# A change to a kernel

A Trainium2 kernel in Tile for eight cores. Each change is traced through the code before it is run; then its result is given, and at the end why.

## The inputs

From the reference program:

~~~python
D_MODEL = 2048
BATCH = 1
SEQ = 256
DEPTH = 2
CHUNK = 64
RMS_EPS = 1e-6
A_HEAD_DIM = 64
A_HEADS = (D_MODEL // 2) // A_HEAD_DIM
A_KV_HEADS = A_HEADS // 4
A_Q_PER_KV = A_HEADS // A_KV_HEADS
A_WIDTH = A_HEADS * A_HEAD_DIM
A_KV_WIDTH = A_KV_HEADS * A_HEAD_DIM
WINDOW = 128
WIN_CHUNKS = WINDOW // CHUNK
BAND = WIN_CHUNKS * CHUNK
GMLP_BLOCK = 128
B_GROUP_DIM = 128
B_GROUPS = (D_MODEL // 2) // B_GROUP_DIM
B_WIDTH = B_GROUPS * B_GROUP_DIM
HYB_IN_WIDTH = A_WIDTH + 2 * A_KV_WIDTH + 2 * B_WIDTH
HYB_MIX_WIDTH = A_WIDTH + B_WIDTH
C_HEAD_DIM = 128
C_HEADS = D_MODEL // C_HEAD_DIM
C_WIDTH = C_HEADS * C_HEAD_DIM
SB_QBLOCK = 128
FFN_HIDDEN = ((8 * D_MODEL // 3 + 255) // 256) * 256
N_EVEN = (DEPTH + 1) // 2
N_ODD = DEPTH // 2
kernel_name = "hybrid_swa_gmlp_stickbreaking_encoder"
_drawn_inputs = setup_float32
def setup_float32(seed: int = 0) -> dict:
    key = jax.random.key(0)
    ks = jax.random.split(key, 20)
    nrm = lambda k, shape, scale: jax.random.normal(k, shape, jnp.float32) * scale
    return {
        "x": nrm(ks[0], (BATCH, SEQ, D_MODEL), 1.0),
        "mixer_norm_w": 1.0 + nrm(ks[1], (DEPTH, D_MODEL), 0.02),
        "ffn_norm_w": 1.0 + nrm(ks[2], (DEPTH, D_MODEL), 0.02),
        "w_ffn_gate": nrm(ks[3], (DEPTH, D_MODEL, FFN_HIDDEN), D_MODEL ** -0.5),
        "w_ffn_up": nrm(ks[4], (DEPTH, D_MODEL, FFN_HIDDEN), D_MODEL ** -0.5),
        "w_ffn_down": nrm(ks[5], (DEPTH, FFN_HIDDEN, D_MODEL), FFN_HIDDEN ** -0.5),
        "hyb_w_in": nrm(ks[6], (N_EVEN, D_MODEL, HYB_IN_WIDTH), D_MODEL ** -0.5),
        "hyb_q_norm_w": 1.0 + nrm(ks[7], (N_EVEN, A_HEAD_DIM), 0.02),
        "hyb_k_norm_w": 1.0 + nrm(ks[8], (N_EVEN, A_HEAD_DIM), 0.02),
        "hyb_sinks": nrm(ks[9], (N_EVEN, A_HEADS), 0.5),
        "hyb_gate_norm_w": 1.0 + nrm(ks[10], (N_EVEN, B_GROUPS, B_GROUP_DIM), 0.02),
        "hyb_w_spatial": nrm(ks[11], (N_EVEN, B_GROUPS, GMLP_BLOCK, GMLP_BLOCK), GMLP_BLOCK ** -0.5),
        "hyb_b_spatial": 1.0 + nrm(ks[12], (N_EVEN, B_GROUPS, GMLP_BLOCK), 0.02),
        "hyb_w_out": nrm(ks[13], (N_EVEN, HYB_MIX_WIDTH, D_MODEL), HYB_MIX_WIDTH ** -0.5),
        "sb_w_qkv": nrm(ks[14], (N_ODD, D_MODEL, 3 * C_WIDTH), D_MODEL ** -0.5),
        "sb_w_out": nrm(ks[15], (N_ODD, C_WIDTH, D_MODEL), C_WIDTH ** -0.5),
    }
def setup_float32(seed=0):
    import zlib
    import numpy as np
    out = dict(_drawn_inputs(seed))
    spreads = {}
    factors = {'mixer_norm_w': 2.754,
     'ffn_norm_w': 3.141,
     'hyb_q_norm_w': 8.0,
     'hyb_k_norm_w': 8.0,
     'hyb_sinks': 7.168,
     'hyb_gate_norm_w': 7.041,
     'hyb_b_spatial': 6.128}
    for name, (base, spread) in spreads.items():
        noise = np.random.default_rng([zlib.crc32(name.encode()), seed]).standard_normal(out[name].shape)
        drawn = base * np.exp(spread * noise) if base else spread * noise
        out[name] = __import__('jax').numpy.asarray(drawn.astype(out[name].dtype))
    for name, factor in factors.items():
        out[name] = (out[name] * factor).astype(out[name].dtype)
    return out
def setup_inputs():
    return {k: jnp.asarray(v).astype(jnp.bfloat16) for k, v in setup_float32(0).items()}
~~~

## The kernel

This version passes the check below. Parts that the changes do not touch are left out, as marked.

~~~python
import numpy as np
import ml_dtypes
from concourse import mybir
import concourse.bass as bass
from concourse.replica_groups import get_hbm_peer
BF = mybir.dt.bfloat16
F32 = mybir.dt.float32
ACT = mybir.ActivationFunctionType
ALU = mybir.AluOpType
AX = mybir.AxisListType
GROUPS = [list(range(8))]
EPS = 1e-6
def input_shard_spec():
    ax = ("core_a", "core_b", "hbm")
    mix = ("hbm", "core_a", "core_b")
    return {
        "x": (None, None, "hbm"),
        "mixer_norm_w": (None, "hbm"),
        "ffn_norm_w": (None, "hbm"),
        "hyb_w_in": (None, "hbm", None),
        "w_ffn_gate": (None, None, ax),
        "w_ffn_up": (None, None, ax),
        "w_ffn_down": (None, ax, None),
        "hyb_w_out": (None, None, mix),
        "sb_w_out": (None, None, mix),
        "hyb_sinks": (None, ax),
# ... lines 27 to 30 left out
def _tables():
    p = np.arange(128)
    ident = np.eye(128, dtype=np.float32)
    q = 128 + p[:, None]
    k = np.arange(256)[None, :]
    dc = q // 64 - k // 64
    dist = np.where((dc == 0) | (dc == 1), np.abs(q - k), 1e9)
    dist = np.concatenate([dist[:, 128:256], dist], axis=1)
    tri = np.where(p[:, None] > p[None, :], -1.0, 0.0)
    keep = np.where(p[:, None] < p[None, :], 1.0, 0.0)
    bias = np.where(p[:, None] >= p[None, :], -30000.0, 0.0)
    bc = np.concatenate([ident, dist, tri, keep, bias], axis=1).astype(ml_dtypes.bfloat16)
    h = np.arange(16)
    slopes = (-(2.0 ** (-8.0 * (h + 1) / 16))).reshape(8, 2).astype(np.float32)
    return bc, slopes
def kernel(tc, ins, outs):
    nc = tc.nc
    out = outs[0]
    x = ins["x"]
    bc_np, sl_np = _tables()
    bc_d = nc.inline_tensor(bc_np, name="bc_tab")
    sl_d = nc.inline_tensor(sl_np, name="sl_tab")
    V, A, P = nc.vector, nc.scalar, nc.tensor
    def behind(one, to):
        tc.add_manual_dep(one.ins, to.ins.name, mybir.DependencyInfo(mybir.DependencyClass.Sync, mybir.DependencyReason.DATA), reason="pace")
    hist = []
    pace = [800000]
    def load(out, in_, after=None):
        size = 2
        for d in out.shape:
            size *= d
        one = nc.sync.dma_start(out=out, in_=in_)
        held = 0
        for to, b in reversed(hist):
            if held >= pace[0]:
                behind(one, to)
                break
            held += b
        if after is not None:
            behind(one, after)
        hist.append((one, size))
        return one
    with tc.sbuf_pool(name="w", bufs=1) as wp, tc.sbuf_pool(name="t", bufs=2) as tp, \
            tc.psum_pool(name="mm", bufs=8) as mm, tc.manual_schedule():
        xg = [wp.tile([128, 8, 256], BF, name=f"xg{h}") for h in range(2)]
        xq = [wp.tile([128, 8, 256], BF, name=f"xq{h}") for h in range(2)]
        a2 = [wp.tile([128, 8, 256], BF, name=f"a2{h}") for h in range(2)]
        mx = [wp.tile([128, 8, 256], BF, name=f"mx{h}") for h in range(2)]
        ssg = [[wp.tile([128, 8, 1], F32, name=f"ssg{i}{h}") for h in range(2)] for i in range(3)]
        shared = [t[:] for t in (*xg, *xq, *a2, *mx, *ssg[0], *ssg[1], *ssg[2])]
        xn = [wp.tile([128, 2048], BF, name=f"xn{h}", tag=f"xn{h}") for h in range(2)]
        xo = wp.tile([128, 2, 256], BF, name="xo")
        wz = wp.tile([128, 16, 768], BF, name="wz", tag="wz")
        wzf = wz[:].rearrange("p k c -> p (k c)")
        win = wzf[:, 0:7168].rearrange("p (k c) -> p k c", k=8)
        wo = wzf[:, 8192:12288].rearrange("p (k c) -> p k c", k=16)
        vec = wp.tile([32, 128], BF, name="vec")
        vec2 = wp.tile([32, 128], BF, name="vec2")
        bc = wp.tile([128, 896], BF, name="bc")
        slope = wp.tile([128, 2], F32, name="slope")
        sinkb = wp.tile([128, 2], BF, name="sinkb")
        ws = wp.tile([128, 128], BF, name="ws")
        bsp = wp.tile([128, 128], BF, name="bsp")
        hT = wp.tile([128, 16, 256], BF, name="hT", tag="hT")
        gu = wp.tile([128, 16, 1408], BF, name="gu", tag="gu")
        wd = [wp.tile([128, 6, 2048], BF, name="wd0")]
        scr = wp.tile([128, 6144], F32, name="scr", tag="wd1")
        used = [0]
        def scratch(n, *dims):
            at, used[0] = used[0], used[0] + n
            if used[0] <= 6144:
                ap = scr[:, at:at + n]
            else:
                at = max(at - 6144, 0)
                used[0] = 6144 + at + n
                ap = wd[0][:, 0:5, :].rearrange("p a b -> p (a b)").bitcast(F32)[:, at:at + n]
            if len(dims) == 2:
                return ap.rearrange("p (a b) -> p a b", a=dims[0])
            if len(dims) == 3:
                return ap.rearrange("p (a b c) -> p a b c", a=dims[0], b=dims[1])
            return ap
        ident, dist = bc[:, 0:128], bc[:, 256:512]
        tri, keep, mbias = (bc[:, 512 + 128 * i:640 + 128 * i] for i in range(3))
        sync = nc.sync.dma_start
        xh = [xn[h][:, 0:1024] for h in range(2)]
        V.memset(vec[:], 0.0)
        V.memset(vec2[:], 0.0)
        sync(out=xh[0], in_=x[0, 0:128, :])
        sync(out=bc[:, 0:128], in_=bc_d[:, 0:128])
        sync(out=xh[1], in_=x[0, 128:256, :])
        aload = A.dma_start
        aload(out=vec[0:8, :], in_=ins["mixer_norm_w"][0].rearrange("(n c) -> n c", c=128))
        pid = nc.sync.partition_id()
        pair = pid // 2
        wi = ins["hyb_w_in"][0].rearrange("(k p) c -> p k c", p=128)
        def ldw(c0, n, off, k0, k1):
            one = sync(out=win[:, k0:k1, c0:c0 + n], in_=wi[:, k0:k1, bass.ds(off, n)])
            hist.append((one, 256 * n * (k1 - k0)))
        pidA = A.partition_id()
        pairA, oA = pidA // 2, (pidA + 1) % 2
        for c0, off in ((256, 1024), (320, 1280)):
            aload(out=win[:, 0:8, c0:c0 + 64], in_=wi[:, :, bass.ds(pairA * 64 + off, 64)])
        A.preload_act_table_set("natural_log_exp_and_others")
        ldw(0, 256, pair * 256, 0, 2)
        ldw(0, 256, pair * 256, 2, 4)
        ldw(0, 256, pair * 256, 4, 8)
        sync(out=sinkb[:], in_=ins["hyb_sinks"][0:1, :].to_broadcast([128, 2]))
        for k0 in range(0, 8, 4):
            ldw(384, 256, pair * 256 + 2560, k0, k0 + 4)
        for k0 in range(0, 8, 4):
            ldw(640, 256, pair * 256 + 1536, k0, k0 + 4)
        sync(out=vec2[6:7, :], in_=ins["hyb_gate_norm_w"][0])
        for r, nm in enumerate(("hyb_q_norm_w", "hyb_k_norm_w")):
            for i in range(2):
                sync(out=vec2[7 + r:8 + r, 64 * i:64 * i + 64], in_=ins[nm][0:1, :])
        sync(out=ws[:], in_=ins["hyb_w_spatial"][0, 0])
        sync(out=bsp[:], in_=ins["hyb_b_spatial"][0].to_broadcast([128, 128]))
        sync(out=xo[:], in_=x[0, :, bass.ds(pair * 256, 256)].rearrange("(h p) c -> p h c", p=128))
        def ldrows(t, src, k0, k1, **kw):
            return load(out=t[:, k0:k1, :], in_=src.rearrange("(k p) c -> p k c", p=128)[:, k0:k1, :], **kw)
        def ldgu(t, l, ks=tuple(range(0, 16, 2)), step=2, gates={}):
            for k0 in ks:
                for nm, c0, c1, d0 in (("w_ffn_gate", 0, 704, 0), ("w_ffn_up", 0, 640, 768), ("w_ffn_up", 640, 704, 704)):
                    load(out=t[:, k0:k0 + step, d0:d0 + c1 - c0],
                         in_=ins[nm][l].rearrange("(k p) c -> p k c", p=128)[:, k0:k0 + step, c0:c1],
                         after=gates.get(k0) if d0 == 0 else None)
        def ldgu_bank(t, l, b, ks=(0, 4, 8, 12), after=None):
            parts = ((("w_ffn_gate", 256 * b, 256, 256 * b), ("w_ffn_up", 256 * b, 256, 768 + 256 * b)) if b < 2 else
                     (("w_ffn_gate", 512, 192, 512), ("w_ffn_up", 640, 64, 704), ("w_ffn_up", 512, 128, 1280)))
            for k0 in ks:
                for nm, c, n, d in parts:
                    load(out=t[:, k0:k0 + 4, d:d + n], in_=ins[nm][l].rearrange("(k p) c -> p k c", p=128)[:, k0:k0 + 4, c:c + n], after=after)
        def ldd(l, after=None):
            src = ins["w_ffn_down"][l]
            for k in range(0, 5):
                ldrows(wd[l], src[0:640], k, k + 1, after=after)
            load(out=wd[l][64:128, 5, :], in_=src[640:704])
        neg1 = wp.tile([128, 128], BF, name="neg1")
# ... lines 169 to 172 left out
        onesf = wp.tile([128, 128], F32, name="onesf")
        V.memset(onesf[:], 1.0)
        one1 = onesf[:, 0:1]
        mhalf = wp.tile([128, 4], F32, name="mhalf")
        V.memset(mhalf[:], -0.5)
        eps1 = wp.tile([128, 1], F32, name="eps1")
        V.memset(eps1[:], EPS)
        cst = wp.tile([128, 1], BF, name="cst")
        V.memset(cst[:], 1.0 / 2048)
        hid = [wp.tile([128, 6, 128], BF, name=f"hid{h}") for h in range(2)]
        for h in range(2):
            V.memset(hid[h][0:64, 5, :], 0.0)
        identf = wp.tile([128, 128], F32, name="identf")
        V.tensor_copy(identf[:], ident)
        xT = [[wp.tile([128, 256], F32, name=f"xT{h}{i}") for i in range(2)] for h in range(2)]
        def bank(name, dt=F32):
            return mm.tile([128, 512 if dt == F32 else 1024], dt, name=name, tag="b")
        def two(ap, n=2):
            return ap.rearrange("p (a t) -> p a t", a=n)
        with tc.collective(replica_groups=GROUPS, sems=44, shared_outs=shared) as cc:
            pidg = nc.gpsimd.partition_id()
            gload = nc.gpsimd.dma_start
            gload(out=slope[:], in_=sl_d[bass.ds(pidg, 1), :].to_broadcast([128, 2]))
            gload(out=bc[:, 256:512], in_=bc_d[:, 256:512])
            for r, (nm, l) in enumerate((("mixer_norm_w", 1), ("ffn_norm_w", 0), ("ffn_norm_w", 1))):
                gload(out=vec2[2 * r:2 * r + 2, :], in_=ins[nm][l, bass.ds(pidg // 2 * 256, 256)].rearrange("(n c) -> n c", c=128))
            semi = iter(cc.sems)
            def bcast(dst, src, a2a=False, src_done=None):
                s = next(semi)
                if a2a:
                    inc = cc.remote_dma_broadcast_einops(dst, src, remote_sem=s, rearrange="R p S f -> S p R f")
                else:
                    inc = cc.remote_dma_broadcast_einops(dst, src, remote_sem=s, repeat="R p f -> S p R f")
                cc.wait_inc(s, inc, acquire=[dst])
                return src_done
            def piece(t, q, n=2):
                w = 2048 // n
                return t[:].rearrange("p r f -> p (r f)")[:, w * q:w * q + w].rearrange("p (r f) -> p r f", r=8)
            def kx(t, k):
                return piece(t, k % 2)[:, k // 2, :]
            def block(r):
                return r % 2 * 4 + r // 2
            def xk(t, k):
                return kx(t, 2 * (k // 2 % 4 * 2 + k // 8) + k % 2)
            ks16 = tuple(range(0, 16, 2)) + tuple(range(1, 16, 2))
            wrm = [xh[0][:, 0:512]]
            def warm(n, w=None, m=None):
                pz = bank("warm")
                for _ in range(n):
                    P.matmul(pz[:], w or ident, m or wrm[0], start=True, stop=True, skip_group_check=True)
            def mkdiag(rstd, eng=V):
                dg = tp.tile([128, 128], F32, name="dg", tag="th", bufs=8)
                eng.tensor_scalar(dg[:], identf[:], rstd, None, op0=ALU.mult)
                return dg
            def mkR(dg, nm):
                pr = bank("pr")
                P.matmul(pr[:, 0:128], onesf[:], dg[:], start=True, stop=True)
                R = wp.tile([128, 128], F32, name=nm, tag=nm)
                V.tensor_copy(R[:], pr[:, 0:128])
                return R
            warm(4, neg1[:], gu[:, 0, 0:512])
            pv = bank("pv", BF)
            vecT = wp.tile([128, 32], F32, name="vecT")
            own1, snd1 = scratch(514), scratch(514)
            snd2 = scratch(512)
            rcv1, rcv2 = (a2[h][:].rearrange("p r f -> p (r f)").bitcast(F32) for h in (1, 0))
            rcv1, rcv2 = rcv1[:, 0:514], rcv2[:, 0:512]
            qkv1, qkvs, qkvr = (t[:, 0:512].rearrange("p (h c) -> p h c", h=2) for t in (own1, snd1, rcv1))
            def swap(dst, src, src_done=None):
                s = next(semi)
                for arm in tc.SwitchCoreId([mybir.EngineType.Pool], n=128):
                    peer = get_hbm_peer(arm.pa)
                    cc.remote_dma(dst, src, remote_sem=s, pid=peer.peer_pid, routing_id=peer.peer_routing_id, dma_engine_mask=peer.peer_dma_mask)
                cc.wait_inc(s, 16, acquire=[dst])
            hTA = wp.tile([128, 3, 256], BF, name="hTA")
            hx = lambda k: hT[:, k, :] if k < 5 else hTA[:, k - 5, :]
            P.transpose(pv[:, 0:32], vec[:], bc[0:32, 0:32])
            for h in range(2):
                c = slice(128 * h, 128 * h + 128)
                pta, ptb = bank("pta", BF), bank("ptb", BF)
                for k in range(8):
                    P.transpose((pta if k < 5 else ptb)[:, 128 * k:128 * k + 128], xh[h][:, 128 * k:128 * k + 128], ident)
                if h == 0:
                    V.tensor_copy(vecT[:, 0:8], pv[:, 0:8])
                V.tensor_tensor(hT[:, 0:5, c], two(pta[:, 0:640], 5), vecT[:, 0:5].unsqueeze(2).to_broadcast([128, 5, 128]), op=ALU.mult)
                for k in range(5, 8):
                    A.activation(hTA[:, k - 5, c], ptb[:, 128 * k:128 * k + 128], ACT.Copy, scale=vecT[:, k:k + 1])
            for h in range(2):
                sqj = tp.tile([128, 1024], BF, name="sqj", tag="t2", bufs=5)
                A.activation(sqj[:], xh[h], ACT.Square, accum_out=snd1[:, 512 + h:513 + h])
            vb = wp.tile([128, 2, 2, 128], BF, name="v0")
            V.memset(vb[:], 0.0)
            nsink = wp.tile([128, 2], F32, name="nsink")
            pqs = [bank(f"pq{h}") for h in range(2)]
            for k in range(8):
                for h in range(2):
                    P.matmul(pqs[h][:, 0:384], hx(k)[:, 128 * h:128 * h + 128], win[:, k, 0:384], start=(k == 0), stop=(k == 7))
            V.tensor_copy(qkvs[:, 0, 0:128], pqs[0][:, bass.ds(oV * 128, 128)])
            A.copy(qkvs[:, 1, 0:128], pqs[1][:, bass.ds(oA * 128, 128)])
            V.tensor_copy(qkvs[:, 0, 128:256], pqs[0][:, 256:384])
            gate1 = A.copy(qkvs[:, 1, 128:256], pqs[1][:, 256:384])
            swap(rcv1, snd1)
            pw, pg, pu = bank("pw", BF), bank("pg"), bank("pu")
            S = [bank(f"S{i}") for i in range(2)]
            pt, ptk, pR = bank("ptq"), bank("ptk"), bank("pR")
            for k in range(8):
                for h in range(2):
                    P.matmul(pg[:, 256 * h:256 * h + 256], hx(k)[:, 128 * h:128 * h + 128], win[:, k, 384:640],
                             start=(k == 0 and h == 0), stop=(k == 7), skip_group_check=True)
            for k in range(8):
                for m in range(2):
                    P.matmul(pu[:, 256 * m:256 * m + 256], win[:, k, 640 + 128 * m:768 + 128 * m], hx(k),
                             start=(k == 0 and m == 0), stop=(k == 7), skip_group_check=True)
            for h in range(2):
                V.tensor_copy(qkv1[:, h, 0:128], pqs[h][:, bass.ds(hV * 128, 128)])
                V.tensor_copy(qkv1[:, h, 128:256], pqs[h][:, 256:384])
            vcol = lambda i: vecT[:, i:i + 1]
            V.tensor_scalar(nsink[:], sinkb[:], -1.0, None, op0=ALU.mult)
            dsl = wp.tile([128, 2, 2, 128], BF, name="dsl")
            for i in range(2):
                V.tensor_scalar(dsl[:, i, 0, :], ident, slope[:, i:i + 1], None, op0=ALU.mult)
                V.scalar_tensor_tensor(dsl[:, i, 1, :], ident, slope[:, i:i + 1], dsl[:, i, 0, :], op0=ALU.mult, op1=ALU.subtract)
            P.transpose(pw[:, 128:160], vec2[:], bc[0:32, 0:32])
            P.transpose(pw[:, 0:128], ws[:], ident)
            for i in range(2):
                for j in range(2):
                    P.matmul(S[i][:, 128:384], dsl[:, i, j, :], dist, start=(j == 0), stop=False, skip_group_check=True)
                    P.matmul(S[i][:, 0:128], dsl[:, i, j, :], dist[:, 128:256], start=False, stop=False, skip_group_check=True)
            pg3 = pg[:].rearrange("p (h c) -> p h c", h=2)
            A.copy(two(snd2[:, 0:256]), pg3[:, :, bass.ds(oA * 128, 128)])
            r8 = wp.tile([128, 2, 4], F32, name="r8")
            em = wp.tile([128, 2], F32, name="em")
            qs = scratch(512, 2, 256)
            qn = scratch(512, 2, 4, 64)
            sq = scratch(384, 2, 192)
            V.tensor_tensor(qs[:, :, 0:192], qkv1[:, :, 0:192], qkvr[:, :, 0:192], op=ALU.add)
            V.tensor_tensor(em[:], snd1[:, 512:514], rcv1[:, 512:514], op=ALU.add)
            V.tensor_tensor(sq, qs[:, :, 0:192], qs[:, :, 0:192], op=ALU.mult)
            V.tensor_scalar(r8[:, :, 3], em[:], 1.0 / 2048, EPS, op0=ALU.mult, op1=ALU.add)
            V.tensor_reduce(r8[:, :, 0:3], sq.rearrange("p h (a d) -> p h a d", a=3), axis=AX.X, op=ALU.add)
            V.tensor_scalar(em[:], r8[:, :, 3], EPS, None, op0=ALU.mult)
            V.scalar_tensor_tensor(r8[:, :, 0:3], r8[:, :, 0:3], 1.0 / 64, em[:].unsqueeze(2).to_broadcast([128, 2, 3]), op0=ALU.mult, op1=ALU.add)
            A.activation(r8[:], r8[:], ACT.Ln)
            A.activation(r8[:], r8[:], ACT.Exp, scale=-0.5)
            gate2 = A.copy(snd2[:, 256:512], pu[:, bass.ds(oA * 256, 256)])
            swap(rcv2, snd2)
            wsT = wp.tile([128, 128], BF, name="wsT")
            V.tensor_copy(vecT[:, 16:32], pw[:, 128:144])
            V.tensor_copy(wsT[:], pw[:, 0:128])
            wqk = wp.tile([128, 1], F32, name="wqk")
            V.tensor_scalar(wqk[:], vcol(23), vcol(24), 0.125, op0=ALU.mult, op1=ALU.mult)
            V.memset(wsT[64:128, 0:64], 0.0)
            V.tensor_tensor(qs[:, :, 192:256], qkv1[:, :, 192:256], qkvr[:, :, 192:256], op=ALU.add)
            for h in range(2):
                V.tensor_tensor(qn[:, h, 0:3, :], two(qs[:, h, 0:192], 3), r8[:, h, 0:3].unsqueeze(2).to_broadcast([128, 3, 64]), op=ALU.mult)
            V.tensor_copy(qn[:, :, 3, :], qn[:, :, 2, :])
            for i in range(2):
                for h in range(2):
                    P.transpose((pt, ptk)[i][:, 128 * h:128 * h + 128], qn[:, h, 2 * i:2 * i + 2, :].rearrange("p a d -> p (a d)"), identf[:])
            gus = scratch(512)
            dgs = [mkdiag(r8[:, h, 3:4]) for h in range(2)]
            qk = scratch(512, 4, 128)
            A.activation(qk[:, 0:2, :], two(pt[:, 0:256]), ACT.Copy, scale=wqk[:])
            V.tensor_copy(qk[:, 2:4, :], two(ptk[:, 0:256]))
            A.preload_act_table_set("exp_and_others")
            V.tensor_tensor(two(gus[:, 0:256]), pg3[:, :, bass.ds(hV * 128, 128)], two(rcv2[:, 0:256]), op=ALU.add)
            for h in range(2):
                nc.gpsimd.tensor_scalar(vb[:, h, 0, 0:64], qs[:, h, 192:256], r8[:, h, 3:4], None, op0=ALU.mult)
                nc.gpsimd.tensor_copy(vb[:, h, 1, 64:128], vb[:, h, 0, 0:64])
            for h in range(2):
                P.matmul(pR[:, 128 * h:128 * h + 128], onesf[:], dgs[h][:], start=(h == 0), stop=True, skip_group_check=True)
            for c, b in ((slice(0, 128), 0), (slice(128, 384), 1)):
                for i in range(2):
                    d = slice(64 * i, 64 * i + 64)
                    P.matmul(S[i][:, c], qk[d, b, :], qk[d, 2:3 + b, :].rearrange("p a t -> p (a t)"), start=False, stop=True, skip_group_check=True)
            gx = scratch(512, 2, 256)
            gt3 = scratch(512, 2, 256)
            def gelu_0(j):
                A.activation(gt3[:, j, :], gx[:, j, :], ACT.Square, scale=0.044715 ** 0.5)
            def gelu_a(j):
                V.scalar_tensor_tensor(gt3[:, j, :], gt3[:, j, :], 1.0, gx[:, j, :], op0=ALU.add, op1=ALU.mult)
            V.tensor_tensor(two(gx[:, 0, :]), two(gus[:, 0:256]), r8[:, :, 3:4].to_broadcast([128, 2, 128]), op=ALU.mult)
            gelu_0(0)
            ng = wp.tile([128, 2, 2], F32, name="ng")
            es = wp.tile([128, 2, 2], F32, name="es")
            sm_ = wp.tile([128, 2, 2], F32, name="sm")
            pr = scratch(768, 2, 384)
            cut = [slice(128 * h, 128 + 256 * h) for h in range(2)]
            def top(h):
                for i in range(2):
                    V.tensor_reduce(ng[:, i, h:h + 1], S[i][:, cut[h]], axis=AX.X, op=ALU.max, negate=True)
                V.tensor_tensor(ng[:, :, h], ng[:, :, h], nsink[:], op=ALU.min)
                V.tensor_tensor(es[:, :, h], ng[:, :, h], nsink[:], op=ALU.subtract)
            def soft(i, h):
                A.activation(pr[:, i, cut[h]], S[i][:, cut[h]], ACT.Exp, bias=ng[:, i, h:h + 1], accum_out=sm_[:, i, h:h + 1])
                if i:
                    A.activation(es[:, :, h], es[:, :, h], ACT.Exp)
            pb = tp.tile([128, 2, 384], BF, name="pb", tag="t2", bufs=5)
            pTs = tp.tile([128, 2, 384], BF, name="pTs", tag="t2", bufs=5)
            def norm(h):
                V.tensor_tensor(sm_[:, :, h], sm_[:, :, h], es[:, :, h], op=ALU.add)
                V.reciprocal(sm_[:, :, h], sm_[:, :, h])
                for i in range(2):
                    V.tensor_scalar(pb[:, i, cut[h]], pr[:, i, cut[h]], sm_[:, i, h:h + 1], None, op0=ALU.mult)
                n = 1 + h
                for i in range(2):
                    for kb in range(n):
                        P.transpose(pT[h][:, 128 * (i * n + kb):128 * (i * n + kb) + 128], pb[:, i, 128 * (h + kb):128 * (h + kb) + 128], ident)
            def av(h, evac):
                n = 1 + h
                evac(pTs[:, :, cut[h]], pT[h][:, 0:256 * n].rearrange("p (i t) -> p i t", i=2))
                for i in range(2):
                    for kb in range(n):
                        P.matmul(po[:, 128 * h:128 * h + 128], vb[:, kb, i, :], pTs[:, i, 128 * (h + kb):128 * (h + kb) + 128],
                                 start=(h == 0 and i == 0 and kb == 0), stop=(i == 1 and kb == h), skip_group_check=True)
            top(0)
            V.tensor_tensor(gus[:, 256:512], pu[:, bass.ds(hV * 256, 256)], rcv2[:, 256:512], op=ALU.add)
            gelu_a(0)
            soft(0, 0)
            soft(1, 0)
            top(1)
            A.activation(gt3[:, 0, :], gt3[:, 0, :], ACT.Tanh, scale=0.7978845608028654)
            V.scalar_tensor_tensor(gx[:, 0, :], gt3[:, 0, :], 1.0, gx[:, 0, :], op0=ALU.add, op1=ALU.mult)
            pT = [bank("pT", BF) for h in range(2)]
            po = bank("po")
            soft(0, 1)
            norm(0)
            V.tensor_tensor(gx[:, 1, :], gus[:, 256:512], pR[:, 0:256], op=ALU.mult)
            gs = wp.tile([128, 2], F32, name="gs")
            for h in range(2):
                g2 = tp.tile([128, 128], F32, name="g2", tag="th", bufs=8)
                A.activation(g2[:], gx[:, 0, 128 * h:128 * h + 128], ACT.Square, scale=0.5, accum_out=gs[:, h:h + 1])
            soft(1, 1)
            gelu_0(1)
            V.tensor_scalar(gs[:], gs[:], 4.0 / 128, 4 * EPS, op0=ALU.mult, op1=ALU.add)
            nc.gpsimd.tensor_tensor(gs[:], gs[:], mhalf[:, 0:2], op=ALU.pow)
            gelu_a(1)
            norm(1)
            av(0, V.tensor_copy)
            A.activation(gt3[:, 1, :], gt3[:, 1, :], ACT.Tanh, scale=0.7978845608028654)
            gh = tp.tile([128, 2, 128], BF, name="gh", tag="th", bufs=8)
            for h in range(2):
                A.activation(gh[:, h, :], gx[:, 0, 128 * h:128 * h + 128], ACT.Copy, scale=gs[:, h:h + 1])
            msgA = wp.tile([128, 256], BF, name="msgA")
            A.copy(msgA[:, 0:128], po[:, 0:128])
            bcast(piece(mx[0], 0), msgA[:, 0:128])
            V.scalar_tensor_tensor(gx[:, 1, :], gt3[:, 1, :], 1.0, gx[:, 1, :], op0=ALU.add, op1=ALU.mult)
            av(1, V.tensor_copy)
            gateA = A.copy(msgA[:, 128:256], po[:, 128:256])
            bcast(piece(mx[0], 1), msgA[:, 128:256])
            pgt = bank("pgt")
            for h in range(2):
                P.matmul(pgt[:, 128 * h:128 * h + 128], gh[:, h, :], wsT[:], start=(h == 0), stop=True, skip_group_check=True)
            gt = scratch(256, 2, 128)
            msgS = wp.tile([128, 256], BF, name="msgS")
            for h in range(2):
                c = slice(128 * h, 128 * h + 128)
                V.scalar_tensor_tensor(gt[:, h, :], pgt[:, c], vcol(22), bsp[:], op0=ALU.mult, op1=ALU.add)
                gateS = V.scalar_tensor_tensor(msgS[:, c], gt[:, h, :], 0.5, gx[:, 1, c], op0=ALU.mult, op1=ALU.mult)
                bcast(piece(mx[1], h), msgS[:, c])
            warm(8)
            V.memset(wd[0][0:64, 5, :], 0.0)
            for k0 in range(0, 16, 8):
                ldrows(wo, ins["hyb_w_out"][0], k0, k0 + 8, after=gate1)
            ldgu(gu, 0, ks=range(0, 8, 2), gates={0: gate2})
            ldgu(gu, 0, ks=(8,), gates={8: gateS})
            def newx(h, src, res, dst, vi, xbuf, ssbuf):
                msg = tp.tile([128, 256], BF, name="msg", tag="th", bufs=8)
                sq = tp.tile([128, 256], BF, name="sqx", tag="th", bufs=8)
                for m in range(2):
                    c = slice(128 * m, 128 * m + 128)
                    if src[m] is None:
                        pass
                    elif res is None:
                        V.tensor_copy(dst[:, c], src[m])
                    else:
                        V.tensor_tensor(dst[:, c], src[m], res[:, c], op=ALU.add)
                    if m == 0:
                        sent_by = A.activation(msg[:, c], dst[:, c], ACT.Copy, scale=vcol(vi + m))
                    else:
                        sent_by = V.tensor_scalar(msg[:, c], dst[:, c], vcol(vi + m), None, op0=ALU.mult)
                    sent[h] = bcast(piece(xbuf, m), msg[:, c], src_done=sent_by)
                    A.activation(sq[:, c], dst[:, c], ACT.Square)
                def send():
                    pss = bank("pss")
                    for m in range(2):
                        P.matmul(pss[:, 0:1], sq[:, 128 * m:128 * m + 128], cst[:], start=(m == 0), stop=(m == 1))
                    sso = tp.tile([128, 1], F32, name="sso", tag="ts", bufs=8)
                    summed[h] = V.tensor_copy(sso[:], pss[:, 0:1])
                    bcast(ssbuf[:], sso[:])
                    def rstd():
                        v = tp.tile([128, 1], F32, name="vs", tag="ts", bufs=8)
                        V.tensor_reduce(v[:], ssbuf[:].rearrange("p r o -> p (r o)"), axis=AX.X, op=ALU.add)
                        V.tensor_scalar(v[:], v[:], EPS, None, op0=ALU.add)
                        r = wp.tile([128, 1], F32, name=f"rs{h}", tag=f"rs{h}")
                        nc.gpsimd.tensor_tensor(r[:], v[:], mhalf[:, 0:1], op=ALU.pow)
                        dg = mkdiag(r[:], nc.gpsimd)
                        return r, lambda: mkR(dg, f"R{h}")
                    return rstd
                return send
# ... lines 473 to 477 left out
            def omm(h, c, m):
                pp = pps[h][:, 128 * m:128 * m + 128]
                if c == 0:
                    P.matmul(pp, xo[:, h, 128 * m:128 * m + 128], ident, start=(m == 0), stop=False, skip_group_check=True)
                for k in range(8):
                    P.matmul(pp, wo[:, 8 * c + k, 128 * m:128 * m + 128], piece(mx[c], h)[:, k, :],
                             start=False, stop=(c == 1 and k == 7), skip_group_check=True)
            def onew(h):
                return newx(h, (pps[h][:, 0:128], pps[h][:, 128:256]), None, xT[h][0], 18, xg[h], ssg[0][h])
# ... lines 487 to 492 left out
            got[1] = onew(1)
            warm(2)
            got[1] = got[1]()
            ldgu(gu, 0, ks=(10, 12, 14), gates={10: summed[0]})
# ... lines 497 to 499 left out
            got[1] = got[1]()
            warm(3)
            wrm[0] = bc[:, 256:768]
            pace[0] = 400000
            A.preload_act_table_set("silu_and_others")
            wqkv = wp.tile([128, 16, 768], BF, name="wqkv", tag="wz")
            wq = ins["sb_w_qkv"][0].rearrange("(k p) c -> p k c", p=128)
            for s, k0 in [(s, k0) for k0 in range(0, 16, 4) for s in range(2)] + [(2, k0) for k0 in range(0, 16, 4)]:
                    load(out=wqkv[:, k0:k0 + 4, 256 * s:256 * s + 256],
                         in_=wq[:, k0:k0 + 4, bass.ds(pid * 256 + 2048 * s, 256)])
            wo1 = wp.tile([128, 16, 256], BF, name="wo1", tag="hT")
            for k0 in range(0, 16, 4):
                ldrows(wo1, ins["sb_w_out"][0], k0, k0 + 4)
            wd.append(wp.tile([128, 6, 2048], BF, name="wd1", tag="wd1"))
            V.memset(wd[1][0:64, 5, :], 0.0)
            def gup(h, xb, kouter=False):
                cols = [[768 * (s // 2) + 128 * (2 * b + s % 2) for s in range(4)] for b in range(2)] + [[640, 512, 1280]]
                pss = [None] * 3
                if kouter:
                    pss = [bank("pgu") for b in range(3)]
                    for k in (0, 2, 1, *range(3, 16)):
                        for b in range(3):
                            for s, c in enumerate(cols[b]):
                                P.matmul(pss[b][:, 128 * s:128 * s + 128], gu[:, k, c:c + 128], xk(xb, k),
                                         start=(k == 0 and s == 0), stop=(k == 15), skip_group_check=True)
                    yield
                for b in range(3):
                    if not kouter:
                        pss[b] = bank("pgu")
                        for s, c in enumerate(cols[b]):
                            for k in ks16:
                                P.matmul(pss[b][:, 128 * s:128 * s + 128], gu[:, k, c:c + 128], xk(xb, k),
                                         start=(k == 0 and s == 0), stop=(k == 15), skip_group_check=True)
                            yield
                    ps = pss[b]
                    if b == 0:
                        R = got[h][1]()
                    if b < 2:
                        Rb = R[:].unsqueeze(1).to_broadcast([128, 2, 128])
                        gr = tp.tile([128, 256], F32, name="gr", tag="t1", bufs=6)
                        V.tensor_tensor(two(gr[:]), two(ps[:, 0:256]), Rb, op=ALU.mult)
                        sg = tp.tile([128, 256], F32, name="sg", tag="t1", bufs=6)
                        A.activation(sg[:], gr[:], ACT.Silu)
                        ur = tp.tile([128, 256], F32, name="ur", tag="t1", bufs=6)
                        V.tensor_tensor(two(ur[:]), two(ps[:, 256:512]), Rb, op=ALU.mult)
                        V.tensor_tensor(hid[h][:, 2 * b:2 * b + 2, :], two(sg[:]), two(ur[:]), op=ALU.mult)
                    else:
                        gr = tp.tile([128, 384], F32, name="gr3", tag="t2", bufs=5)
                        V.tensor_tensor(two(gr[:], 3), two(ps[:, 0:384], 3), R[:].unsqueeze(1).to_broadcast([128, 3, 128]), op=ALU.mult)
                        sg = tp.tile([128, 256], F32, name="sg", tag="t1", bufs=6)
                        A.activation(sg[64:128, 128:256], gr[0:64, 0:128], ACT.Silu)
# ... lines 551 to 555 left out
            def evac(i, o, src):
                if i % 2:
                    return A.copy(o, src)
                return V.tensor_copy(o, src)
            def down(h, wd, nat=False, early=2, kouter=False):
                dm = wp.tile([128, 8, 256], BF, name=f"dm{h}", tag=f"xn{h}")
                dmf = dm[:].rearrange("p r f -> p (r f)")
                psb = {}
                def go(b, ks):
# ... lines 565 to 572 left out
                    else:
                        for s in range(4):
                            M = 2 * block(4 * (b % 2) + s) + b // 2
                            for k in ks:
                                P.matmul(ps[:, 128 * s:128 * s + 128], wd[:, k, 128 * M:128 * M + 128], hid[h][:, k, :],
                                         start=(s == 0 and k == 0), stop=(k == 5), skip_group_check=True)
                early = 4 if kouter else early
                if kouter:
# ... lines 581 to 588 left out
                for b in range(4):
# ... lines 590 to 592 left out
                    if nat == 4 and b == 3:
                        A.copy(dmf[:, 1792:2048], psb[b][:, 256:512])
                    if nat == 4:
                        bcast(piece(a2[h], b, 4), piece(dm, b, 4), a2a=True)
                    elif b % 2:
                        bcast(piece(a2[h], b // 2), piece(dm, b // 2), a2a=True)
                    yield
            def sum8(*sums):
                ts = [tp.tile([128, 512], F32, name="s8", tag="t2", bufs=5) for _ in sums]
                for t, (dst, src, res) in zip(ts, sums):
                    V.tensor_tensor(two(t[:], 4), src[:, 0:4, :], src[:, 4:8, :], op=ALU.add)
                for t, (dst, src, res) in zip(ts, sums):
                    V.tensor_tensor(t[:, 0:256], t[:, 0:256], t[:, 256:512], op=ALU.add)
                for t, (dst, src, res) in zip(ts, sums):
                    V.tensor_tensor(t[:, 0:128], t[:, 0:128], res, op=ALU.add)
                for t, (dst, src, res) in zip(ts, sums):
                    V.tensor_tensor(dst, t[:, 0:128], t[:, 128:256], op=ALU.add)
            def reduce0(h):
                sum8((xT[h][1][:, 0:128], piece(a2[h], 0), xT[h][0][:, 0:128]))
            def reduce(h, vi, xbuf, ssbuf):
                ps = bank("pred")
                src = piece(a2[h], 1)
                for r in range(8):
                    P.matmul(ps[:, 0:128], ident, src[:, r, :], start=(r == 0), stop=(r == 7))
                return newx(h, (None, ps[:, 0:128]), xT[h][0], xT[h][1], vi, xbuf, ssbuf)
            def step(gen, n=1):
                for _ in range(n):
                    next(gen)
            def run(gen):
                for _ in gen:
                    pass
            qk1 = [wp.tile([128, 4, 128], BF, name=f"qk1{h}") for h in range(2)]
            v1 = [wp.tile([128, 256], BF, name=f"v1{h}") for h in range(2)]
            rs = [None, None]
            def qkp(h):
                ps = bank("pqk")
                for m in range(2):
                    for s in range(4):
                        for k in range(m, 16, 2):
                            P.matmul(ps[:, 128 * s:128 * s + 128], wqkv[:, k, 128 * s:128 * s + 128],
                                     xk(xq[h], k), start=(s == 0 and k == 0), stop=(k == 15), skip_group_check=True)
                        if s % 2:
                            yield
                r, mk = got[h]
                R = mk()
# ... lines 638 to 642 left out
            def vp(h):
                pv = bank("pv1")
                for k in range(16):
                    P.matmul(pv[:, 0:256], xk(xq[h], k), wqkv[:, k, 512:768], start=(k == 0), stop=(k == 15))
                    if k == 7:
                        yield
                A.activation(v1[h][:], pv[:, 0:256], ACT.Copy, scale=rs[h][:])
                yield
            mixed = [None, None]
            def attn1(h):
# ... lines 653 to 660 left out
                ab = tp.tile([128, 512], F32, name="ab", tag="t2", bufs=5)
                A.activation(ab[:, 0:w], z, ACT.Abs)
                A.activation(ab[:, 0:w], ab[:, 0:w], ACT.Exp, scale=-1.0)
                l = tp.tile([128, 512], F32, name="l", tag="t2", bufs=5)
                A.activation(l[:, 0:w], ab[:, 0:w], ACT.Ln, bias=one1)
                sp = tp.tile([128, 512], BF, name="sp", tag="t1", bufs=6)
# ... lines 667 to 669 left out
                lb = tp.tile([128, 512], F32, name="lb", tag="t2", bufs=5)
# ... lines 671 to 682 left out
                wt = tp.tile([128, 512], BF, name="wt", tag="t1", bufs=6)
# ... lines 684 to 689 left out
                ms = wp.tile([128, 256], BF, name=f"ms{h}")
# ... lines 691 to 698 left out
            def oproj(h):
                pp = bank("pout")
                for ks in (range(0, 16, 2), range(1, 16, 2)):
                    for m in range(2):
                        for k in ks:
                            P.matmul(pp[:, 128 * m:128 * m + 128], wo1[:, k, 128 * m:128 * m + 128], kx(mx[h], k),
                                     start=(m == 0 and k == 0), stop=(k == 15), skip_group_check=True)
                return newx(h, (pp[:, 0:128], pp[:, 128:256]), xT[h][1], xT[h][0], 20, xg[h], ssg[2][h])
            def final(h, q, n):
                w = 256 // n
                src = piece(a2[h], q, n)
                y = wp.tile([128, w], BF, name=f"y{h}{q}")
# ... lines 711 to 805 left out
~~~

## The check

Each version is built for the chip and then run in the instruction-level simulator with its race detector on. The run must end, and the outputs must be finite and agree with the reference within bounds. A version can fail by a data race, a semaphore race, a deadlock, NaN or inf, wrong values, a read of memory that it has not written, or a refusal by the build. The simulator fills memory that was never written with NaN and refuses most reads of bytes that still belong to an earlier tile. Tile gives a tile its slot at its first write; tiles of one tag take their slots in the order in which the code first writes them, while other ready work may be reordered; a deadlock over slots is found when the kernel is built.

## Change 1, to the kernel above

~~~diff
--- before.py
+++ after.py
@@ -128,12 +128,14 @@
             hist.append((one, 256 * n * (k1 - k0)))
         pidA = A.partition_id()
         pairA, oA = pidA // 2, (pidA + 1) % 2
-        for c0, off in ((256, 1024), (320, 1280)):
-            aload(out=win[:, 0:8, c0:c0 + 64], in_=wi[:, :, bass.ds(pairA * 64 + off, 64)])
+        for k0 in (0, 4):
+            for c0, off in ((256, 1024), (320, 1280)):
+                aload(out=win[:, k0:k0 + 4, c0:c0 + 64], in_=wi[:, k0:k0 + 4, bass.ds(pairA * 64 + off, 64)])
         A.preload_act_table_set("natural_log_exp_and_others")
         ldw(0, 256, pair * 256, 0, 2)
         ldw(0, 256, pair * 256, 2, 4)
-        ldw(0, 256, pair * 256, 4, 8)
+        ldw(0, 256, pair * 256, 4, 6)
+        ldw(0, 256, pair * 256, 6, 8)
         sync(out=sinkb[:], in_=ins["hyb_sinks"][0:1, :].to_broadcast([128, 2]))
         for k0 in range(0, 8, 4):
             ldw(384, 256, pair * 256 + 2560, k0, k0 + 4)
@@ -141,11 +143,9 @@
             ldw(640, 256, pair * 256 + 1536, k0, k0 + 4)
         sync(out=vec2[6:7, :], in_=ins["hyb_gate_norm_w"][0])
         for r, nm in enumerate(("hyb_q_norm_w", "hyb_k_norm_w")):
-            for i in range(2):
-                sync(out=vec2[7 + r:8 + r, 64 * i:64 * i + 64], in_=ins[nm][0:1, :])
+            sync(out=vec2[7 + r:8 + r, :].rearrange("p (i c) -> p i c", i=2), in_=ins[nm][0:1, :].unsqueeze(1).to_broadcast([1, 2, 64]))
         sync(out=ws[:], in_=ins["hyb_w_spatial"][0, 0])
         sync(out=bsp[:], in_=ins["hyb_b_spatial"][0].to_broadcast([128, 128]))
-        sync(out=xo[:], in_=x[0, :, bass.ds(pair * 256, 256)].rearrange("(h p) c -> p h c", p=128))
         def ldrows(t, src, k0, k1, **kw):
             return load(out=t[:, k0:k1, :], in_=src.rearrange("(k p) c -> p k c", p=128)[:, k0:k1, :], **kw)
         def ldgu(t, l, ks=tuple(range(0, 16, 2)), step=2, gates={}):
@@ -271,7 +271,15 @@
             A.copy(qkvs[:, 1, 0:128], pqs[1][:, bass.ds(oA * 128, 128)])
             V.tensor_copy(qkvs[:, 0, 128:256], pqs[0][:, 256:384])
             gate1 = A.copy(qkvs[:, 1, 128:256], pqs[1][:, 256:384])
+            for k0 in range(0, 16, 8):
+                ldrows(wo, ins["hyb_w_out"][0], k0, k0 + 8, after=gate1)
+            sync(out=xo[:], in_=x[0, :, bass.ds(pair * 256, 256)].rearrange("(h p) c -> p h c", p=128))
             swap(rcv1, snd1)
+            dsl = wp.tile([128, 2, 2, 128], BF, name="dsl")
+            dsf = wp.tile([128, 2, 128], F32, name="dsf")
+            nc.gpsimd.tensor_tensor(dsf[:], identf[:].unsqueeze(1).to_broadcast([128, 2, 128]), slope[:].unsqueeze(2).to_broadcast([128, 2, 128]), op=ALU.mult)
+            nc.gpsimd.tensor_copy(dsl[:, 0], dsf[:])
+            nc.gpsimd.tensor_tensor(dsl[:, 1], dsf[:], dsl[:, 0], op=ALU.subtract)
             pw, pg, pu = bank("pw", BF), bank("pg"), bank("pu")
             S = [bank(f"S{i}") for i in range(2)]
             pt, ptk, pR = bank("ptq"), bank("ptk"), bank("pR")
@@ -288,16 +296,12 @@
                 V.tensor_copy(qkv1[:, h, 128:256], pqs[h][:, 256:384])
             vcol = lambda i: vecT[:, i:i + 1]
             V.tensor_scalar(nsink[:], sinkb[:], -1.0, None, op0=ALU.mult)
-            dsl = wp.tile([128, 2, 2, 128], BF, name="dsl")
-            for i in range(2):
-                V.tensor_scalar(dsl[:, i, 0, :], ident, slope[:, i:i + 1], None, op0=ALU.mult)
-                V.scalar_tensor_tensor(dsl[:, i, 1, :], ident, slope[:, i:i + 1], dsl[:, i, 0, :], op0=ALU.mult, op1=ALU.subtract)
             P.transpose(pw[:, 128:160], vec2[:], bc[0:32, 0:32])
             P.transpose(pw[:, 0:128], ws[:], ident)
             for i in range(2):
                 for j in range(2):
-                    P.matmul(S[i][:, 128:384], dsl[:, i, j, :], dist, start=(j == 0), stop=False, skip_group_check=True)
-                    P.matmul(S[i][:, 0:128], dsl[:, i, j, :], dist[:, 128:256], start=False, stop=False, skip_group_check=True)
+                    P.matmul(S[i][:, 128:384], dsl[:, j, i, :], dist, start=(j == 0), stop=False, skip_group_check=True)
+                    P.matmul(S[i][:, 0:128], dsl[:, j, i, :], dist[:, 128:256], start=False, stop=False, skip_group_check=True)
             pg3 = pg[:].rearrange("p (h c) -> p h c", h=2)
             A.copy(two(snd2[:, 0:256]), pg3[:, :, bass.ds(oA * 128, 128)])
             r8 = wp.tile([128, 2, 4], F32, name="r8")
@@ -406,23 +410,24 @@
             gelu_0(1)
             V.tensor_scalar(gs[:], gs[:], 4.0 / 128, 4 * EPS, op0=ALU.mult, op1=ALU.add)
             nc.gpsimd.tensor_tensor(gs[:], gs[:], mhalf[:, 0:2], op=ALU.pow)
+            warm(4)
+            norm(1)
             gelu_a(1)
-            norm(1)
             av(0, V.tensor_copy)
+            gh = tp.tile([128, 2, 128], BF, name="gh", tag="th", bufs=8)
+            for h in range(2):
+                A.activation(gh[:, h, :], gx[:, 0, 128 * h:128 * h + 128], ACT.Copy, scale=gs[:, h:h + 1])
             A.activation(gt3[:, 1, :], gt3[:, 1, :], ACT.Tanh, scale=0.7978845608028654)
-            gh = tp.tile([128, 2, 128], BF, name="gh", tag="th", bufs=8)
-            for h in range(2):
-                A.activation(gh[:, h, :], gx[:, 0, 128 * h:128 * h + 128], ACT.Copy, scale=gs[:, h:h + 1])
             msgA = wp.tile([128, 256], BF, name="msgA")
             A.copy(msgA[:, 0:128], po[:, 0:128])
             bcast(piece(mx[0], 0), msgA[:, 0:128])
+            pgt = bank("pgt")
+            for h in range(2):
+                P.matmul(pgt[:, 128 * h:128 * h + 128], gh[:, h, :], wsT[:], start=(h == 0), stop=True, skip_group_check=True)
+            av(1, V.tensor_copy)
             V.scalar_tensor_tensor(gx[:, 1, :], gt3[:, 1, :], 1.0, gx[:, 1, :], op0=ALU.add, op1=ALU.mult)
-            av(1, V.tensor_copy)
             gateA = A.copy(msgA[:, 128:256], po[:, 128:256])
             bcast(piece(mx[0], 1), msgA[:, 128:256])
-            pgt = bank("pgt")
-            for h in range(2):
-                P.matmul(pgt[:, 128 * h:128 * h + 128], gh[:, h, :], wsT[:], start=(h == 0), stop=True, skip_group_check=True)
             gt = scratch(256, 2, 128)
             msgS = wp.tile([128, 256], BF, name="msgS")
             for h in range(2):
@@ -430,10 +435,8 @@
                 V.scalar_tensor_tensor(gt[:, h, :], pgt[:, c], vcol(22), bsp[:], op0=ALU.mult, op1=ALU.add)
                 gateS = V.scalar_tensor_tensor(msgS[:, c], gt[:, h, :], 0.5, gx[:, 1, c], op0=ALU.mult, op1=ALU.mult)
                 bcast(piece(mx[1], h), msgS[:, c])
-            warm(8)
+            warm(3)
             V.memset(wd[0][0:64, 5, :], 0.0)
-            for k0 in range(0, 16, 8):
-                ldrows(wo, ins["hyb_w_out"][0], k0, k0 + 8, after=gate1)
             ldgu(gu, 0, ks=range(0, 8, 2), gates={0: gate2})
             ldgu(gu, 0, ks=(8,), gates={8: gateS})
             def newx(h, src, res, dst, vi, xbuf, ssbuf):
~~~

### Trace

1. The diff, in order.
 - `win` columns 256:384 load in two k halves, and `ldw(0, …, 4, 8)` becomes 4:6 and 6:8.
 - `vec2` rows 7 and 8 are each filled by one broadcast DMA.
 - The `xo` load and the two `wo` loads move to just after `gate1`.
 - `dsl` is built on GpSimd through a new F32 tile `dsf` [128,2,128]; its layout becomes [half, head], and the S matmuls index `dsl[:, j, i, :]`.
 - `warm(4)` is added, taking one more bank of tag "b".
 - `norm(1)`, `gelu_a(1)`, `gh`, Tanh, the `pgt` matmuls and `av(1)` are reordered.
 - `warm(8)` becomes `warm(3)`.

2. Do the split loads still cover `win`? The A queue issues k0=0 with columns 256:320 and 320:384, then the same at k0=4, so k 0..7 is covered. The SP queue writes columns 0:256 for k 0:2, 2:4, 4:6 and 6:8. The `hist` sizes are 256·256·2 = 131072 for each two-k part, and the old four-k part becomes two of these. Bytes and writers agree, so this closes.

3. For `vec2[7 + r:8 + r, :]` viewed as [1,2,64], the source is a repeated row [1,2,64]. The destination names each element once, and the Trainium skill's DMA page lets a source repeat. Partition 7 or 8 is selected by dim 0. `V.memset(vec2[:], 0.0)` precedes it, and `P.transpose(pw[:, 128:160], vec2[:], …)` follows it. Closed.

4. Can the moved `wo` and `xo` loads form a cycle? The `wo` loads are held behind `gate1`, the A copy of `pqs[1][:, 256:384]`. That copy needs `win` columns 0:384 and `xh`, whose loads come earlier. The other loads still needed by the early phase (`ws`, `bsp`, `vec2`, `win` 384:896) are also issued on SP before `wo`. Nothing that `gate1` needs stands behind it. `wo` occupies elements 8192:12288 of `wz`, while `win` ends at 7168, so they do not overlap. `xo` is first read in `omm`, later. The `ldgu` loads keep their order after `wo`. No cycle.

5. Are the new GpSimd operands legal? `identf`, `slope`, `dsf` and `dsl` are all in SBUF, so no PSUM operand reaches GpSimd. `identf` is written by V earlier, and `slope` by the first `gload`. `dsf[p,i,c] = identf[p,c]·slope[p,i]`. `dsl[:,0]` is its bf16 rounding and `dsl[:,1]` is the residue. Each core of GpSimd reads only partitions it wrote itself, and Tile supplies waits besides.

6. Is the index swap right? The old `dsl[:, i, j]` was head i, half j. The new write puts half on dim 1 and head on dim 2, and the read is `dsl[:, j, i, :]`. For i=1, j=0 that is the high half of head 1; for i=1, j=1 it is the residue of head 1. `start=(j == 0)` is unchanged. The values agree.

7. Does the extra bank starve tag "b"? In order of first write: warm, pv, pta, ptb, pta, ptb, pq0, pq1, then pg, pu, pw, S0, S1, ptq, ptk, pR, then pT0, warm(4), pT1, po, pgt, warm(3). If slots rotate, warm(4) follows `pu`, whose last read is the `gus[:, 256:512]` add, well before. pT1 follows `pw`, read into `vecT` and `wsT`. po follows S0, last read by `soft(0, 1)`; pgt follows S1, last read by `soft(1, 1)`. All those readers precede in the code, so no bank waits on a later instruction.

8. Does the reordered block cycle between queues? V runs norm(1), gelu_a(1), the av(0) copy, the av(1) copy, then the `gx` update. A runs gh, Tanh, the msgA copy, then gateA. PE runs warm, the pT1 transposes, av(0), pgt, av(1). `gh` needs `gs` from the Pool `pow`, written earlier; Tanh needs gelu_a(1); pgt needs `gh` and `wsT`. Every need points backward.

9. Does pgt between the halves of `po` break accumulation? `po` has start only at h=0, i=0, kb=0, and pgt is another bank. The PSUM page says `first_mm` clears only its own bank's bits, so av(1) still finds clear bits at columns 128:256 and overwrites. The tag "th" order (dg, dg, g2, g2, gh) is unchanged, as are the `scratch` order and its total, 6020 of 6144.

10. Does `dsf` fit? It adds 256·4 = 1024 bytes per partition, in a pool with one slot per tag. Shared tiles are 8·4096 + 6·32 = 32960.
 - xn 8192, xo 1024, wz 24576, vec pair 512, bc 1792, ws and bsp 512: 69568.
 - hT 8192, gu 45056, wd0 24576, scr/wd1 24576: 171968.
 - neg1 256, onesf 512, hid 3072, identf 512, xT 4096, vecT 128, R 1024, hTA 1536: 183104.
 - vb 1024, dsl 1024, wsT 256, msgA and msgS 1024, qk1 2048, v1 1024, ms 1024: 190528.
 - Pool `t`: t2 5·2048, th 8·512, t1 6·1024 = 20480, giving 211008.
 - `y`, 256 bf16 columns for each h in all: 1024, giving 212032.

11. The small tiles at 32-byte padding: slope, sinkb, mhalf, eps1, cst, two rs, nsink, r8, em, wqk, ng, es, sm and gs are 15·32 = 480, and ts is 8·32 = 256. The sum is 212768 before the change. The SBUF page gives 224 KiB less 16 KiB, or 212992, so 224 bytes remain. Lines left out, in `final` and `attn1` among others, can only add. With `dsf` the sum is 213792, over by 800 bytes; even without padding it is over. `dsl` only moved, and no printed tile was removed or shrunk to pay for it.

12. How firm is that limit? The page says about 208 KiB, and the count of `y` assumes that calls of `final` cover all 256 columns once under separate names, which the left-out callers would settle. The passing total fits the same limit, so the count does not contradict it.

13. Ordering, banks, values and operands close. What remains is an allocation overrun found at build, ahead of any run. The forecast is a refusal for space, with doubt over the exact reserve.

Verdict before the run: the build refuses it (chance of passing: 39 in 100).

### Result

The version was refused by the build.

~~~text
ValueError: Not enough space for pool "t" with 20.25 kb per partition, max_allocated=0 in MemoryType.SB. There was 19.3125 kb per partition left
Pool allocated at kernel.py:84
~~~

## Trying a fix

Steps 10, 11 and 13 found this fault. Pool "t" asks for 20.25 kb, 20736 bytes; 19.3125 kb, 19776, remain: 960 short. `dsf` added 1024. The repair can drop that slot; `xT[0][0]`, F32 [128,256] and idle until `newx`, can hold `dsf`.

~~~diff
--- before.py
+++ after.py
@@ -277,8 +277,8 @@
             swap(rcv1, snd1)
             dsl = wp.tile([128, 2, 2, 128], BF, name="dsl")
-            dsf = wp.tile([128, 2, 128], F32, name="dsf")
-            nc.gpsimd.tensor_tensor(dsf[:], identf[:].unsqueeze(1).to_broadcast([128, 2, 128]), slope[:].unsqueeze(2).to_broadcast([128, 2, 128]), op=ALU.mult)
-            nc.gpsimd.tensor_copy(dsl[:, 0], dsf[:])
-            nc.gpsimd.tensor_tensor(dsl[:, 1], dsf[:], dsl[:, 0], op=ALU.subtract)
+            dsf = two(xT[0][0][:])
+            nc.gpsimd.tensor_tensor(dsf, identf[:].unsqueeze(1).to_broadcast([128, 2, 128]), slope[:].unsqueeze(2).to_broadcast([128, 2, 128]), op=ALU.mult)
+            nc.gpsimd.tensor_copy(dsl[:, 0], dsf)
+            nc.gpsimd.tensor_tensor(dsl[:, 1], dsf, dsl[:, 0], op=ALU.subtract)
             pw, pg, pu = bank("pw", BF), bank("pg"), bank("pu")
             S = [bank(f"S{i}") for i in range(2)]
~~~

Without its own slot for `dsf`, 20800 bytes remain for the 20736 of pool "t", 64 to spare. `newx` later overwrites both halves of `xT[0][0]`, and Tile makes those writes wait for the two GpSimd reads, which depend on nothing later. The new risk is small. A second fault could still hide in the reordered banks, the broadcast DMA into `vec2` or the GpSimd operands, none of which has yet run; they look sound. Chance of passing: 86 in 100.

The patched version passed the check.

The message gives the 960 bytes that were missing. The run confirms that freeing the 1024 bytes of `dsf` is enough and that no second fault of this check was hidden; the patched version was not run on a chip. The patch cures the fault, keeping the GpSimd construction. It gives up only the independence of `dsf` and `xT[0][0]`: the later writes of that tile wait for the GpSimd reads. That `xT[0][0]` is idle until `newx` rests in part on left-out lines, among them the call of `onew(0)`; the passing run agrees with it. Another F32 tile of that shape, such as `xT[1][1]`, looks usable too. No run tested the reordered hunks alone.

## Why change 1 failed

The deciding rule comes from the message: all SBUF pools open at the same time must fit together in a partition. A tile under a new tag, which is its name where no tag is given, costs its full bytes in a `bufs=1` pool, even if it is used only for a moment, unless it is given an `offset=` or a `bufs=` of its own. The error names the pool that no longer fits, not necessarily the one that grew. Before the change a spare of 64 bytes protected these lines.

On a chip. The build refuses this version, so no program exists and nothing reaches a chip.

The trace in hindsight. The forecast was right, by the right cause. Steps 10 and 11 decided it. Two numbers of step 11 are false: "so 224 bytes remain" should be 64, and "over by 800 bytes" should be 960; both miss by 160 bytes. The step had allowed that left-out lines "can only add"; whether those bytes are tiles in such lines or a slightly different reserve, the message does not say. The trace's sum for pool `t`, 20480 in step 10 plus 256 in step 11, is what the build asked for. The result settles step 12's doubt about the limit for this change. Step 10's 1024 bytes for `y` rested on left-out callers. Step 4 is wrong in one detail that makes no cycle: of `vec2`, SP loads only rows 6 to 8, while rows 0 to 5 are loaded by `gload` on the GpSimd queue. Step 5 says that each core "reads only partitions it wrote itself", but `identf` is written by V and `slope` by a DMA; Tile's waits order those two. The other steps, on order, banks and values, were not run in the failing version; the patched version, which keeps those hunks, passed.

To carry over. When a change adds a tile under a new tag to a `bufs=1` SBUF pool of a nearly full kernel, add its bytes per partition to the full total of all SBUF pools open at the same time, and check whether any tile was removed or shrunk to pay for it.
